# A change to a kernel

A Trainium2 kernel in raw Bass. Each change is traced through the code before it is run; then its result is given, and at the end why.

## The inputs

From the reference program:

~~~python
D_MODEL = 1024
BATCH = 1
SEQ = 512
DEPTH = 2
MEM_LEN = 256
EPS = 1e-6
N_EVEN = (DEPTH + 1) // 2
N_ODD = DEPTH // 2
HEAD_DIM = 64
SWA_Q_HEADS = (D_MODEL // 2) // HEAD_DIM
SWA_KV_HEADS = SWA_Q_HEADS // 4
WINDOW = 128
SWA_Q_COLS = SWA_Q_HEADS * HEAD_DIM
SWA_KV_COLS = SWA_KV_HEADS * HEAD_DIM
SWA_COLS = SWA_Q_COLS + 2 * SWA_KV_COLS
RWKV_HEADS = (D_MODEL // 2) // HEAD_DIM
RWKV_WIDTH = RWKV_HEADS * HEAD_DIM
RWKV_DECAY_RANK = 64
RWKV_A_RANK = 64
RWKV_GATE_RANK = 128
RWKV_COLS = 3 * RWKV_WIDTH + RWKV_DECAY_RANK + RWKV_A_RANK + RWKV_GATE_RANK
RWKV_LN_EPS = 64e-5
EVEN_IN_COLS = SWA_COLS + RWKV_COLS
EVEN_MIX_WIDTH = SWA_Q_COLS + RWKV_WIDTH
GLA_HEADS = 4
GLA_KEY_WIDTH = D_MODEL // 2
GLA_VAL_WIDTH = D_MODEL
GLA_DK = GLA_KEY_WIDTH // GLA_HEADS
GLA_DV = GLA_VAL_WIDTH // GLA_HEADS
GLA_GATE_RANK = 16
GLA_GATE_NORM = 16.0
GLA_CHUNK = 64
ODD_IN_COLS = 2 * GLA_KEY_WIDTH + 2 * GLA_VAL_WIDTH + GLA_GATE_RANK
XA_HEADS = 4
XA_HEAD_DIM = 128
~~~

The reference program's inputs, by name, type and shape:

~~~text
x: float32 [1, 512, 1024]
mem: float32 [1, 256, 1024]
norm_mix: float32 [2, 1024]
norm_xattn: float32 [2, 1024]
norm_moe: float32 [2, 1024]
norm_final: float32 [1024]
ev_w_in: float32 [1, 1024, 2560]
ev_sinks: float32 [1, 8]
ev_mu: float32 [1, 1792]
ev_w0: float32 [1, 512]
ev_w2: float32 [1, 64, 512]
ev_a0: float32 [1, 512]
ev_a2: float32 [1, 64, 512]
ev_g2: float32 [1, 128, 512]
ev_k_k: float32 [1, 512]
ev_k_a: float32 [1, 512]
ev_r_k: float32 [1, 8, 64]
ev_lnx_w: float32 [1, 512]
ev_lnx_b: float32 [1, 512]
ev_w_out: float32 [1, 1024, 1024]
od_w_in: float32 [1, 1024, 3088]
od_gate_up: float32 [1, 16, 512]
od_gate_b: float32 [1, 512]
od_onorm: float32 [1, 256]
od_w_out: float32 [1, 1024, 1024]
mem_norm: float32 [1024]
mem_wk: float32 [1024, 512]
mem_wv: float32 [1024, 512]
xa_wq: float32 [2, 1024, 512]
xa_wo: float32 [2, 512, 1024]
moe_w_group: float32 [2, 1024, 4]
moe_b_group: float32 [2, 4]
moe_w_expert: float32 [2, 1024, 32]
moe_b_expert: float32 [2, 32]
moe_w1: float32 [2, 32, 1024, 512]
moe_w3: float32 [2, 32, 1024, 512]
moe_w2: float32 [2, 32, 512, 1024]
~~~

## The kernel

This version passes the check below. Parts that the changes do not touch are left out, as marked.

~~~python
from contextlib import ExitStack
import concourse.bass as bass
from concourse import mybir
from concourse.alu_op_type import AluOpType as ALU
F32 = mybir.dt.float32
I32 = mybir.dt.int32
U32 = mybir.dt.uint32
ACT = mybir.ActivationFunctionType
AX = mybir.AxisListType
P = 128
SEQ, D, MEM = 512, 1024, 256
KD = D // P
TT = SEQ // P
MT = MEM // P
HD = 64
CH = 128
NCH = SEQ // CH
LEVELS = 7
EPS = 1e-6
GN_EPS = 64e-5
DECAY = 0.6065306597126334
GATE_NORM = 16.0
NEG = -1e30
NG, NE, NX = 4, 8, 32
NR = NG + NX
BLK = 64
NBLK = 52
NPAIR = NBLK // 2
MIN_TRIPS, MAX_TRIPS = SEQ * 2 // BLK // 2, 24
EXPERT = (3, 0)
FF = 512
PARAMS = {}
NPAR = 0
# ... lines 34 to 36 left out
    PARAMS[_name] = (NPAR, _n)
    NPAR += _n
LOADS = [("ev_q", 2), ("ev_kvx", 0), ("ev_r", 1), ("ev_k", 2), ("ev_v", 0), ("ev_o0", 1), ("ev_o1", 2),
# ... lines 40 to 43 left out
DMAS_OF = {"ev_q": 16, "ev_kvx": 2, "ev_o0": 3, "ev_o1": 3}
DONE = {"ev_q": ("proj_done", 4), "ev_kvx": ("proj_done", 8), "ev_r": ("proj_done", 12), "ev_k": ("proj_done", 16),
# ... lines 46 to 50 left out
PLAN_V = 5
def use_of(name):
    slot, loaded, former = dict(LOADS)[name], 0, None
    for n, sl in LOADS:
        if sl == slot:
            loaded += 16 * DMAS_OF.get(n, 1)
            if n == name:
                return slot, loaded, former
            former = DONE[n]
class Steps:
    def __init__(self, eng, sem):
        self.eng, self.sem, self.n, self.base = eng, sem, 0, 0
    def did(self, ins):
        ins.then_inc(self.sem, 1)
        self.n += 1
    def settle(self):
        self.eng.wait_ge(self.sem, self.base + self.n)
    def then(self, ins):
        self.did(ins)
        self.settle()
    def enter(self, i, per):
        self.outer, self.per = self.base + self.n, per
        self.base, self.n = i * per + self.outer, 0
    def leave(self, trips):
        assert self.n == self.per, (self.n, self.per)
        self.base, self.n = 0, self.outer + trips * self.per
def halves(ap, l):
    blocks = ap.rearrange("p (b h w) -> p b h w", h=2, w=1 << l)
    return blocks[:, :, 0, :], blocks[:, :, 1, :]
def trunk(nc, a, hrows, out):
    with ExitStack() as ctx:
        KB = 1024
        cursor = [16512]
        def sb(name, shape, dt=F32, at=None):
            size = 4
            for n in shape[1:]:
                size *= n
            if at is None:
                at = cursor[0]
                cursor[0] += -(-size // 32) * 32
            return nc.alloc_sbuf_tensor_at(name, shape, dt, offset=at, align_bytes=4)
        XT = sb("XT", [P, KD, SEQ])
        HT_AT = cursor[0]
        HT = sb("HT", [P, KD, SEQ])
        RING = cursor[0]
        W = [sb(f"W{i}", [P, 4096]) for i in range(6)]
        W8 = [w[:, :].rearrange("p (k n) -> p k n", k=8) for w in W]
        W4 = [w[:, :].rearrange("p (k n) -> p k n", k=4) for w in W]
        WORK = cursor[0]
        cursor[0] += 72 * KB
        ident = sb("ident", [P, P])
        ones = sb("ones", [P, P])
# ... lines 103 to 113 left out
        def col(name, k):
            c = PARAMS[name][0] + k
            return par[:, c:c + 1]
        xin = sb("xin", [P, TT, D], at=WORK + 8 * KB)
        prow = sb("prow", [NPAR, P], at=WORK)
        brow = sb("brow", [1, 80], at=WORK + KB)
# ... lines 120 to 125 left out
        SO = sb("SO", [P, 4, SEQ], at=WORK + 48 * KB)
# ... lines 127 to 136 left out
        AR = sb("AR", [P, 4, 2, CH], at=S3)
        BT = sb("BT", [P, 4, CH], at=S3 + 4 * KB)
        KT = sb("KT", [P, 4, CH], at=S3 + 6 * KB)
        TOK = sb("TOK", [P, 4, 512], at=S3 + 8 * KB)
        MA = sb("MA", [P, 4, 2, 2, CH], at=S3 + 16 * KB)
        MK = sb("MK", [P, 4, 2, 2, CH], at=S3 + 24 * KB)
        XI = [sb(f"XI{r}", [P, 4, CH], at=S3 + (32 + 8 * r) * KB) for r in range(2)]
        XJ = [sb(f"XJ{r}", [P, 4, CH], at=S3 + (34 + 8 * r) * KB) for r in range(2)]
        TL = [sb(f"TL{r}", [P, 4, CH], at=S3 + (36 + 8 * r) * KB) for r in range(2)]
        UL = [sb(f"UL{r}", [P, 4, CH], at=S3 + (38 + 8 * r) * KB) for r in range(2)]
        AKV = sb("AKV", [P, 512], at=HT_AT)
        WT = sb("WT", [P, 4, CH], at=HT_AT + 2 * KB)
        Us = sb("Us", [P, 4, 2, HD], at=HT_AT + 4 * KB)
        CS = sb("CS", [P, 4, CH], at=HT_AT + 6 * KB)
# ... lines 151 to 154 left out
        VC = sb("VC", [P, 4, CH], at=WORK + 68 * KB)
        Ep = sb("Ep", [P, 4, CH], at=WORK + 70 * KB)
        Epp = Dp
        RH = sb("RH", [P, 4, CH], at=WORK + 56 * KB)
# ... lines 159 to 252 left out
        act_ = [sb(f"act{b}", [P, 4, BLK], at=M3 + 18 * KB + KB * b) for b in range(2)]
        spread = sb("spread", [P, SEQ], at=M3 + 20 * KB)
        osb = sb("osb", [P, TT, D], at=WORK)
        ps = ctx.enter_context(nc.psum_tensor("ps", [P, 8, 512], F32))
        s = {n: ctx.enter_context(nc.semaphore(n)) for n in (
            "v_step", "a_step", "g_step",
            "consts", "par_in", "par_turned", "par_ready", "x_in", "x_turned", "lora_in",
            "xt_ready", "sq_ready", "sum_ready", "rstd_ready", "h_ready", "proj_done", "proj_taken", "res_done",
            "sm_scored", "sm_max", "sm_exp", "sm_norm", "sm_turned", "sm_pt", "sm_pv", "sm_out",
            "shifted", "pre_v", "pre_a", "pre_p", "post_v", "post_a", "post_p",
            "ck_cs", "ck_rh", "ck_sn", "ck_exp", "ck_el", "ck_vc", "ck_turned", "ck_tok", "ck_mat", "ck_masked", "ck_y", "ck_y_in", "ck_s",
            "iv_tl", "iv_u", "iv_ul", "iv_v", "iv_x", "akv_done", "akv_in", "wt_done", "wt_in", "u_done", "u_in",
            "g_cs", "g_exp", "g_scaled", "g_copied", "g_turned", "g_tok", "g_mat", "g_masked", "g_y", "g_sq", "g_sum", "g_ln", "g_rs",
# ... lines 266 to 271 left out
        w_loaded = [ctx.enter_context(nc.semaphore(f"w_loaded{i}")) for i in range(3)]
        w13_in, w2_in = ([ctx.enter_context(nc.semaphore(f"{n}{b}")) for b in range(2)] for n in ("w13_in", "w2_in"))
# ... lines 274 to 299 left out
            def load(name):
                slot, _, former = use_of(name)
                if former:
                    sp.wait_ge(s[former[0]], former[1])
                for dst, src in sources[name]:
                    if len(dst.shape) == 3 and len(src.shape) == 2:
                        src = src.rearrange("(k p) n -> p k n", p=P)
                    sp.dma_start(dst, src).then_inc(w_loaded[slot], 16)
            def load_expert(L, b, e, i, pairs):
                w1, w3, w2 = (a[k][L][e][0].rearrange("(k p) n -> p k n", p=P) for k in ("moe_w1", "moe_w3", "moe_w2"))
                if i is not None:
                    sp.wait_ge(s["hh_done"], i * 2 + (pairs * 2 + (b + L + 1)))
                sp.dma_start(W8[EXPERT[b]], w1).then_inc(w13_in[b], 16)
                sp.dma_start(W8[EXPERT[b] + 1], w3).then_inc(w13_in[b], 16)
                if i is not None:
                    sp.wait_ge(s["y_done"], i * 2 + (pairs * 2 + (b + L + 1)))
                sp.dma_start(W4[EXPERT[b] + 2], w2).then_inc(w2_in[b], 16)
            def experts(L, pairs):
                sp.wait_ge(s["plan_v"], PLAN_V * (L + 1))
                trips = sp.value_load(nit[0:1, 0:1], min_val=MIN_TRIPS, max_val=MAX_TRIPS)
                def block(b, i):
                    e = sp.value_load(bei[0:1, bass.ds(i * 2 + b, 1)], min_val=0, max_val=NX - 1)
                    load_expert(L, b, bass.ds(e, 1), None if isinstance(i, int) else i, pairs)
                block(1, 0)
                with sp.Fori(1, trips) as i:
                    block(0, i)
                    block(1, i)
                return trips
            def first_expert(L, pairs):
                sp.wait_ge(s["res_done"], 8 + 16 * L)
                load_expert(L, 0, slice(0, 1), None, pairs)
# ... lines 331 to 347 left out
        def _(pool):
            st = Steps(pool, s["g_step"])
            g = nc.gpsimd
            st.then(g.memset(ident[:, :], 0.0))
            st.then(g.affine_select(out=ident[:, :], in_=ident[:, :], compare_op=ALU.not_equal, fill=1.0, base=0,
                                    pattern=[[-1, P]], channel_multiplier=1))
            st.then(g.memset(ones[:, :], 1.0))
            st.then(g.memset(cst[:, 0:1], EPS))
            st.then(g.memset(cst[:, 1:2], GN_EPS))
            st.then(g.memset(pair[:, :], 0.0))
            for r in range(2):
                st.then(g.memset(pair[64 * r:64 * r + 64, 64 * r:64 * r + 64], 1.0))
            for v in range(2):
                st.then(g.memset(tri[:, v, :], 1.0))
                st.then(g.affine_select(out=tri[:, v, :], in_=tri[:, v, :], compare_op=ALU.is_ge, fill=0.0, base=v - 1,
                                        pattern=[[1, P]], channel_multiplier=-1))
# ... lines 364 to 379 left out
            st.then(g.memset(skT[:, 0:P], 0.0))
            g.memset(sv[:, 0, :], 0.0).then_inc(s["consts"], 1)
            def even():
                with pool.Fori(0, NCH) as c:
                    pool.wait_ge(s["pre_v"], 2)
                    pool.wait_ge(s["ck_turned"], c * 4 + 1)
                    g.tensor_copy(VC[:, :, :], Vt[:, :, bass.ds(c * CH, CH)]).then_inc(s["ck_vc"], 1)
                    pool.wait_ge(s["ck_el"], c + 1)
                    pool.wait_ge(s["ck_y_in"], c + 1)
                    pool.sem_inc(s["go"], 1)
                    g.tensor_copy(RH[:, :, :], AR[:, :, 1, :]).then_inc(s["ck_rh"], 1)
            def odd():
                pool.sem_inc(s["g_out"], 1)
                pool.wait_ge(s["proj_taken"], DONE["od_v1"][1])
                pool.wait_ge(s["g_scaled"], 1)
                def copy(c):
                    pool.wait_ge(s["g_added"], c + 1)
                    g.tensor_copy(gkc[c % 2][:, :, :], gk[:, :, c * CH:c * CH + CH])
                    g.tensor_copy(gvc[c % 2][:, :], gv[:, c, :]).then_inc(s["g_copied"], 1)
                copy(0)
                copy(1)
                for c in range(NCH):
                    y = HT[:, :, c * CH:c * CH + CH]
                    yh = y.rearrange("p (h u) t -> p h u t", u=2)
                    pool.wait_ge(s["g_rs"], c + 1)
                    g.tensor_tensor(yh, yh, grs[:, :, :].unsqueeze(2).broadcast_to([P, 4, 2, CH]), ALU.mult).then_inc(s["g_half"], 1)
                    pool.wait_ge(s["g_half"], c + 1)
                    g.tensor_tensor(y, y, og[:, :, c * CH:c * CH + CH], ALU.mult).then_inc(s["g_out"], 1)
                    if c + 2 < NCH:
                        copy(c + 2)
            def moe(L, pairs):
                pool.wait_ge(s["h_ready"], 8 * (4 + 3 * L))
                st.then(g.iota(io[:, :], pattern=[[1, SEQ]], base=0, channel_multiplier=0, allow_small_or_imprecise_dtypes=True))
                st.then(g.iota(io64[:, :], pattern=[[64, 8]], base=0, channel_multiplier=0, allow_small_or_imprecise_dtypes=True))
# ... lines 414 to 418 left out
                def gather(column):
                    st2.then(g.tensor_copy(idc[:, :], column))
                    pool.sem_inc(s["go"], 1)
                    g.indirect_dma_start(out=xg[:, :], out_offset=None, in_=hrows[:, :],
                                         in_offset=bass.IndirectOffsetOnAxis(ap=idc[:, :], axis=0)).then_inc(s["xg_in"], 16)
# ... lines 424 to 439 left out
        def _(act):
            st = Steps(act, s["a_step"])
# ... lines 442 to 459 left out
            def norm(src, squares, width, early=False):
                for q in range(4):
                    if early:
                        act.wait_ge(s["xt_ready"], n["xt"] - 6 + 2 * q)
                    sc.activation(squares[:, 2 * q:2 * q + 2, :], src[:, 2 * q:2 * q + 2, :], ACT.Square).then_inc(s["sq_ready"], 1)
                n["norm"] += 1
                act.wait_ge(s["sum_ready"], n["norm"])
                if n["norm"] > 1:
                    act.wait_ge(s["h_ready"], 8 * (n["norm"] - 1))
                inverse_root(rs[:, 0:width], ps[:, 7, 0:width], D, 0).then_inc(s["rstd_ready"], 1)
            def inverse_root(dst, src, count, eps, sem=None, value=None):
                ins = sc.activation(dst, src, ACT.Ln, bias=cst[:, eps:eps + 1], scale=1.0 / count)
                if sem is None:
                    st.then(ins)
                else:
                    ins.then_inc(sem, 1)
                    act.wait_ge(sem, value)
                return sc.activation(dst, dst, ACT.Exp, scale=-0.5)
            def take(dst, src=None, last=True, func=ACT.Copy, **k):
                act.wait_ge(s["proj_done"], n["proj"] + 1)
                if src is None:
                    src = ps[:, n["proj"] % 2, :]
                ins = sc.activation(dst, src, func, **k)
                if last:
                    ins.then_inc(s["proj_taken"], 1)
                    n["proj"] += 1
            def even():
# ... lines 487 to 492 left out
                def swa_exp(b):
                    act.wait_ge(s["sm_max"], b + 1)
                    for h in range(8):
                        sc.activation(sp[:, h, :], sp[:, h, :], ACT.Exp, bias=snm[:, h:h + 1], accum_out=sden[:, h:h + 1])
                    sc.activation(ses, ses, ACT.Exp).then_inc(s["sm_exp"], 1)
                def swa_pt(b):
                    act.wait_ge(s["sm_turned"], b + 1)
                    sc.activation(spT[:, :].rearrange("p (b n) -> p b n", b=4), ps[:, 4:8, :], ACT.Copy).then_inc(s["sm_pt"], 1)
                def swa_out(b):
                    act.wait_ge(s["sm_pv"], b + 1)
                    sc.activation(SO[:, :, b * P:b * P + P], ps[:, 2, :].rearrange("p (j q) -> p j q", j=4), ACT.Copy).then_inc(s["sm_out"], 1)
                tiles = [X2[:, 0, :], X2[:, 1, :]] + [t[:, j, :] for t in (Rt, Kt, Vt) for j in range(4)]
                mus = [12, 13] + list(range(12))
# ... lines 506 to 530 left out
                def decays(c):
                    act.wait_ge(s["ck_cs"], c + 1)
                    sc.activation(Ep[:, :, :], CS[:, :, :], ACT.Exp, scale=-DECAY)
                    sc.activation(Em[:, :, :], CS[:, :, :], ACT.Exp, scale=DECAY)
                    sc.activation(Epp[:, :, :], Dp[:, :, :], ACT.Exp, scale=-DECAY)
                    sc.activation(pc, mid, ACT.Exp, scale=-DECAY).then_inc(s["ck_exp"], 1)
                decays(0)
                with act.Fori(0, NCH) as c:
                    for k in range(4):
                        act.wait_ge(s["ck_turned"], c * 4 + (k + 2))
                        sc.activation(TOK[:, k, :], ps[:, k, :], ACT.Copy).then_inc(s["ck_tok"], 1)
                    act.wait_ge(s["akv_done"], c + 1)
                    sc.activation(AKV[:, :], ps[:, 3, :], ACT.Copy).then_inc(s["akv_in"], 1)
                    for l in range(LEVELS):
                        for r in range(2):
                            k = 2 * l + r
                            act.wait_ge(s["iv_u"], c * (2 * LEVELS) + (k + 1))
                            sc.activation((XI if l == 0 else UL)[r][:, :, :].rearrange("p j t -> p (j t)"), ps[:, r, :],
                                          ACT.Copy).then_inc(s["iv_ul"], 1)
                        if l == 2:
                            decays(c + 1)
                    act.wait_ge(s["wt_done"], c + 1)
                    sc.activation(WT[:, :, :].rearrange("p j t -> p (j t)"), ps[:, 7, :], ACT.Copy).then_inc(s["wt_in"], 1)
                    act.wait_ge(s["u_done"], c + 1)
                    sc.activation(Us[:, :, :, :].rearrange("p j r v -> p r j v"),
                                  ps[:, 0:2, 0:256].rearrange("p r (j v) -> p r j v", j=4), ACT.Copy).then_inc(s["u_in"], 1)
                    act.wait_ge(s["ck_y"], c + 1)
                    sc.activation(HT[:, 4:8, bass.ds(c * CH, CH)], ps[:, 4, :].rearrange("p (j t) -> p j t", j=4),
                                  ACT.Copy).then_inc(s["ck_y_in"], 1)
                act.wait_ge(s["post_v"], 3)
                sc.activation(KKt[:, :, :], HT[:, 4:8, :], ACT.Square).then_inc(s["post_a"], 1)
# ... lines 562 to 564 left out
            def cross(L):
                if L == 0:
                    act.wait_ge(s["xt_ready"], n["xt"] - 7)
                    act.dma_start(memin[:, :, :], a["mem"][0].rearrange("(t p) d -> p t d", p=P)).then_inc(s["mem_in"], 16)
                norm(XT, xsq, SEQ, early=True)
# ... lines 570 to 581 left out
                def exps(t):
                    act.wait_ge(s["sm_max"], off + t + 1)
                    for h in range(4):
                        q = 4 * (t % 2) + h
                        ins = sc.activation(xp[:, t % 2, h, :], ps[:, 4 + 2 * (t % 2) + h // 2, MEM * (h % 2):MEM * (h % 2) + MEM], ACT.Exp,
                                            bias=snm[:, q:q + 1], scale=P ** -0.5, accum_out=sden[:, q:q + 1])
                    ins.then_inc(s["sm_exp"], 1)
                exps(0)
                for t in range(TT):
                    if t + 1 < TT:
                        exps(t + 1)
                    act.wait_ge(s["sm_turned"], off + t + 1)
                    sc.activation(xpT[:, :, t * P:t * P + P], ps[:, 2:4, :].rearrange("p b (c q) -> p (b c) q", c=4), ACT.Copy).then_inc(s["sm_pt"], 1)
                for h in range(4):
                    act.wait_ge(s["sm_pv"], 4 + 4 * L + h + 1)
                    sc.activation(xo[:, h, :], ps[:, 4 + h, :], ACT.Copy).then_inc(s["sm_out"], 1)
                n["xt"] += 8
            def odd():
# ... lines 600 to 621 left out
                with act.Fori(0, NCH) as c:
                    act.wait_ge(s["g_turned"], c + 1)
                    sc.activation(gkt[:, :], ps[:, 0, :], ACT.Copy).then_inc(s["g_tok"], 1)
                    act.wait_ge(s["g_y"], c + 1)
                    y = ps[:, 2:4, :].rearrange("p b (k t) -> p (b k) t", k=4)
                    sc.activation(gsq[:, :, :], y, ACT.Square).then_inc(s["g_sq"], 1)
                    sc.activation(HT[:, :, bass.ds(c * CH, CH)], y, ACT.Copy).then_inc(s["g_sq"], 1)
                    act.wait_ge(s["g_sum"], c + 1)
                    act.wait_ge(s["g_out"], c + 1)
                    inverse_root(grs[:, :, :].rearrange("p h t -> p (h t)"), ps[:, 6, :], 256, 0, s["g_ln"], c + 1).then_inc(s["g_rs"], 1)
                n["xt"] += 8
            def moe(L, pairs):
# ... lines 634 to 636 left out
                for t in range(TT):
                    act.wait_ge(s["h_turned"], TT * L + t + 1)
                    sc.activation(hk[:, t, :].rearrange("p (b n) -> p b n", b=2), ps[:, 2 * (t % 2):2 * (t % 2) + 2, :], ACT.Copy).then_inc(s["h_taken"], 1)
                    act.wait_ge(s["h_taken"], TT * L + t + 1)
                    act.dma_start(hrows[t * P:t * P + P, :], hk[:, t, :]).then_inc(s["h_stored"], 16)
# ... lines 642 to 647 left out
                with act.Fori(0, trips) as i:
                    for b in range(2):
                        k = i * 2 + (pairs * 2 + b)
                        act.wait_ge(s["hh_done"], k + (L + 3))
                        sc.activation(hs[b][:, :], ps[:, 2 + b, :], ACT.Copy).then_inc(s["hs_in"], 1)
                        act.wait_ge(s["hs_turned"], k + 1)
                        sc.activation(sl[b][:, :, :], ps[:, 4, :].rearrange("p (f c) -> p f c", f=4)[:, :, 0:BLK], ACT.Silu).then_inc(s["sl_in"], 1)
# ... lines 655 to 667 left out
            for t in range(TT):
                act.wait_ge(s["f_turned"], t + 1)
                sc.activation(osb[:, t, :].rearrange("p (b n) -> p b n", b=2), ps[:, 2 * (t % 2):2 * (t % 2) + 2, :], ACT.Copy).then_inc(s["f_taken"], 1)
        @block.tensor
        def _(pe):
            te = nc.tensor
            n = {"proj": 0, "norm": 0, "h": 0, "xt": 8}
            def mm(o, l, r, first=True, last=True):
                return te.matmul(o, l, r, start=first, stop=last)
            for name, first in (("ck_turned", 1), ("hh_done", 1), ("y_done", 1), ("xg_turned", 1), ("g_added", 2)):
                pe.sem_inc(s[name], first)
            pe.wait_ge(s["consts"], 1)
            pe.wait_ge(s["x_in"], 16)
            for k in range(KD):
                for t in range(TT):
                    ins = te.transpose(ps[:, k, t * P:t * P + P], xin[:, t, k * P:k * P + P], ident[:, :])
                ins.then_inc(s["x_turned"], 1)
            pe.wait_ge(s["xt_ready"], 2)
            pe.wait_ge(s["par_in"], 16 * (len(PARAMS) + 5))
            te.transpose(ps[:, 0, 0:NPAR], prow[:, :], ident[0:NPAR, 0:NPAR]).then_inc(s["par_turned"], 1)
            mm(ps[:, 1, 0:80], ones[0:1, :], brow[0:1, :]).then_inc(s["par_turned"], 1)
            def norm(dst, width):
                pe.wait_ge(s["xt_ready"], n["xt"])
                if n["norm"]:
                    pe.wait_ge(s["rstd_ready"], n["norm"])
                for q in range(4):
                    pe.wait_ge(s["sq_ready"], 4 * n["norm"] + q + 1)
                    for k in (2 * q, 2 * q + 1):
                        ins = mm(ps[:, 7, 0:width], ones[:, :], dst[:, k, :], k == 0, k == KD - 1)
                ins.then_inc(s["sum_ready"], 1)
                n["norm"] += 1
            def normed(k):
                pe.wait_ge(s["h_ready"], 8 * (n["norm"] - 1) + k + 1)
            def project(o, pairs, first=False):
                if n["proj"] >= 2:
                    pe.wait_ge(s["proj_taken"], n["proj"] - 1)
                for k, (l, r) in enumerate(pairs):
                    if first:
                        normed(k)
                    ins = mm(o, l, r, k == 0, k == len(pairs) - 1)
                n["proj"] += 1
                ins.then_inc(s["proj_done"], 1)
            def bank():
                return ps[:, n["proj"] % 2, :]
            def weights(name):
                slot, loaded, _ = use_of(name)
                pe.wait_ge(w_loaded[slot], loaded)
                return slot
            def residual(tiles_of, count):
                for mt in range(KD):
                    if mt >= 2:
                        pe.wait_ge(s["xt_ready"], n["xt"] + mt - 1)
                    pairs = tiles_of(mt)
                    for k, (l, r) in enumerate(pairs):
                        ins = mm(ps[:, 2 + mt % 2, :], l, r, k == 0, k == len(pairs) - 1)
                    ins.then_inc(s["res_done"], 1)
                n["xt"] += 8
            def even():
                norm(HT, SEQ)
                slot = weights("ev_q")
                for j in range(4):
                    project(bank(), [(W8[slot][:, k, P * j:P * j + P], HT[:, k, :]) for k in range(KD)], first=j == 0)
                slot = weights("ev_kvx")
                project(bank(), [(W8[slot][:, k, 0:P], HT[:, k, :]) for k in range(KD)])
                pe.wait_ge(s["proj_taken"], n["proj"] - 1)
                for t in range(TT):
# ... lines 734 to 738 left out
                def scores(b):
                    pe.wait_ge(s["proj_taken"], 5 if b == 0 else 6)
                    if b:
                        pe.wait_ge(s["sm_pt"], b)
                    for j in range(4):
                        for g in range(2):
                            r = slice(64 * g, 64 * g + 64)
                            ins = mm(ps[:, 4 + 2 * g + j // 2, 256 * (j % 2):256 * (j % 2) + 256],
                                     sqT[r, j, b * P:b * P + P], skT[r, b * P:b * P + 2 * P])
                    ins.then_inc(s["sm_scored"], 1)
                def turn(b):
                    pe.wait_ge(s["sm_norm"], b + 1)
                    for i in range(16):
                        ins = te.transpose(ps[:, 4 + i // 4, P * (i % 4):P * (i % 4) + P], sp[:, i // 2, P * (i % 2):P * (i % 2) + P], ident[:, :])
                    ins.then_inc(s["sm_turned"], 1)
                def pv(b):
                    pe.wait_ge(s["sm_pt"], b + 1)
                    if b:
                        pe.wait_ge(s["sm_out"], b)
                    for j in range(4):
                        for g in range(2):
                            for half in range(2):
                                i = 2 * (4 * g + j) + half
                                ins = mm(ps[64 * g:64 * g + 64, 2, j * P:j * P + P], sv[:, b + half, 64 * g:64 * g + 64],
                                         spT[:, P * i:P * i + P], half == 0, half == 1)
                    ins.then_inc(s["sm_pv"], 1)
# ... lines 765 to 777 left out
                pv(3)
                pe.wait_ge(s["lora_in"], 48)
                pe.wait_ge(s["pre_a"], 1)
                for r in range(2):
# ... lines 782 to 787 left out
                with pe.Fori(0, NCH) as c:
# ... lines 789 to 807 left out
                    pe.wait_ge(s["ck_tok"], c * 4 + 4)
                    for j in range(4):
                        for r in range(2):
                            h = 64 * (2 * j + r)
                            ins = mm(ps[:, 3, h:h + 64], MK[:, j, r, 0, :], TOK[:, 3, h:h + 64])
                    ins.then_inc(s["akv_done"], 1)
                    for l in range(LEVELS):
                        for r in range(2):
                            k = 2 * l + r
                            pe.wait_ge(s["iv_tl"], c * (2 * LEVELS) + (k + 1))
                            if l == 1:
                                pe.wait_ge(s["iv_ul"], c * (2 * LEVELS) + (r + 1))
                            if l > 1:
                                pe.wait_ge(s["iv_x"], c * (2 * LEVELS - 2) + (k - 3))
                            for j in range(4):
                                o = ps[:, r, j * P:j * P + P]
                                if l == 0:
                                    ins = te.transpose(o, XJ[r][:, j, :], ident[:, :])
                                else:
                                    ins = mm(o, TL[r][:, j, :], XI[r][:, j, :])
                            ins.then_inc(s["iv_u"], 1)
                        if l == 0:
                            continue
                        for r in range(2):
                            k = 2 * l + r
                            pe.wait_ge(s["iv_ul"], c * (2 * LEVELS) + (k + 1))
                            for j in range(4):
                                if l < LEVELS - 1:
                                    mm(ps[:, 5 + r, j * HD:j * HD + HD], XJ[r][:, j, :], halves(UL[r][:, j, :], l)[0])
                                ins = mm(ps[:, (2, 4)[r], j * HD:j * HD + HD], UL[r][:, j, :], halves(XJ[r][:, j, :], l)[1])
                            ins.then_inc(s["iv_v"], 1)
                    for r in range(2):
                        pe.wait_ge(s["iv_x"], c * (2 * LEVELS - 2) + (2 * LEVELS - 3 + r))
                        for j in range(4):
                            h = 64 * (2 * j + r)
                            ins = mm(ps[64 * r:64 * r + 64, 7, j * P:j * P + P], TOK[:, 0, h:h + 64], XJ[r][:, j, :])
                    ins.then_inc(s["wt_done"], 1)
                    pe.wait_ge(s["akv_in"], c + 1)
                    pe.wait_ge(s["wt_in"], c + 1)
# ... lines 847 to 912 left out
                def scores(t):
                    if t >= 2:
                        pe.wait_ge(s["sm_exp"], off + t - 1)
                    for h in range(4):
                        ins = mm(ps[:, 4 + 2 * (t % 2) + h // 2, MEM * (h % 2):MEM * (h % 2) + MEM], xq[:, h, t * P:t * P + P], mkT[:, h, :])
                    ins.then_inc(s["sm_scored"], 1)
# ... lines 919 to 1023 left out
                def turn_rows(arrived):
                    pe.wait_ge(s["xg_in"], arrived)
                    for k in range(KD):
                        ins = te.transpose(ps[:, k // 4, P * (k % 4):P * (k % 4) + P], xg[:, k * P:k * P + P], ident[:, :])
                    ins.then_inc(s["xg_turned"], 1)
                def add_pair(free):
                    for k in range(KD):
                        free(k)
                        ins = mm(ps[:, (5, 7)[k % 2], :], ysb[:, k * P:k * P + P], spread[:, :])
                        ins.then_inc(s["added"], 1)
# ... lines 1034 to 1067 left out
                def taken(k):
                    if k >= 2:
                        pe.wait_ge(s["xt_ready"], n["xt"] + k - 1)
# ... lines 1071 to 1089 left out
        def _(dve):
# ... lines 1091 to 1093 left out
            def bcast(ap, shape):
                return ap.broadcast_to(shape)
# ... lines 1096 to 1098 left out
                ve.tensor_copy(XT[:, k, :], ps[:, k, :]).then_inc(s["xt_ready"], 1)
# ... lines 1100 to 1104 left out
            def norm(src, dst, width, gain, first):
                n["norm"] += 1
                dve.wait_ge(s["rstd_ready"], n["norm"])
                for k in range(KD):
                    ve.scalar_tensor_tensor(dst[:, k, :], src[:, k, :], col(gain, first + k), rs[:, 0:width], ALU.mult, ALU.mult).then_inc(s["h_ready"], 1)
            def residual():
                for mt in range(KD):
                    dve.wait_ge(s["res_done"], n["res"] + mt + 1)
                    ve.tensor_tensor(XT[:, mt, :], ps[:, 2 + mt % 2, :], XT[:, mt, :], ALU.add).then_inc(s["xt_ready"], 1)
                n["res"] += 8
            n["res"] = 0
            def even():
                dve.wait_ge(s["par_ready"], 1)
                norm(XT, HT, SEQ, "norm_mix", 0)
                def softmax(b):
# ... lines 1120 to 1129 left out
                    st.then(ve.reciprocal(srec, sden))
                    ve.tensor_tensor(sp[:, :, :], sp[:, :, :], bcast(srec.unsqueeze(2), [P, 8, 2 * P]), ALU.mult).then_inc(s["sm_norm"], 1)
                tiles = [X2[:, 0, :], X2[:, 1, :]] + [t[:, j, :] for t in (Rt, Kt, Vt) for j in range(4)]
                for i, dst in enumerate(tiles):
# ... lines 1134 to 1138 left out
                def cumulate(t):
                    for j in range(4):
                        ins = ve.tensor_tensor_scan(CS[:, j, :], ones[:, :], SGt[:, j, t], 0.0, ALU.mult, ALU.add)
                    st.then(ins)
                    st.then(ve.tensor_copy(mid.unsqueeze(2), CS[:, :, CH // 2 - 1:CH // 2]))
                    st.then(ve.tensor_tensor(CS[:, :, :], CS[:, :, :], bcast(mid.unsqueeze(2), [P, 4, CH]), ALU.subtract))
                    ve.tensor_tensor(Dp[:, :, :], CS[:, :, :], SGt[:, :, t], ALU.subtract).then_inc(s["ck_cs"], 1)
                def scale(t):
                    ve.tensor_tensor(AR[:, :, 1, :], Rt[:, :, t], Ep[:, :, :], ALU.mult)
                    ve.scalar_tensor_tensor(AR[:, :, 0, :], KKt[:, :, t], -1.0, Epp[:, :, :], ALU.mult, ALU.mult)
                    ve.tensor_tensor(BT[:, :, :], At[:, :, t], Em[:, :, :], ALU.mult)
                    ve.tensor_tensor(KT[:, :, :], Kt[:, :, t], Em[:, :, :], ALU.mult).then_inc(s["ck_el"], 1)
# ... lines 1151 to 1160 left out
                st.then(ve.tensor_tensor(At[:, :, :], At[:, :, :], KKt[:, :, :], ALU.mult))
                ve.memset(St[:, :, :], 0.0).then_inc(s["pre_v"], 1)
                dve.wait_ge(s["pre_v"], 2)
                dve.wait_ge(s["ck_exp"], 1)
                scale(slice(0, CH))
                with dve.Fori(0, NCH) as c:
                    st.enter(c, 9 + 2 * (LEVELS - 2))
                    following = bass.ds((c + 1) % NCH * CH, CH)
                    st.then(ve.tensor_copy(fc.unsqueeze(2), Ep[:, :, CH - 1:CH]))
                    st.then(ve.tensor_tensor(Sn[:, :, :], St[:, :, :], bcast(pc.unsqueeze(2), [P, 4, HD]), ALU.mult))
                    dve.sem_inc(s["ck_sn"], 1)
                    for x, dst in enumerate((MA, MK)):
                        for q in range(2):
# ... lines 1174 to 1178 left out
                                                 bcast(tri[:, :, :].rearrange("p x t -> p (x t)").unsqueeze(1), [P, 2, 2 * CH]),
                                                 ALU.mult).then_inc(s["ck_masked"], 1)
                    dve.wait_ge(s["ck_masked"], c * 8 + 8)
                    def masked(r, l):
                        return ve.tensor_tensor(TL[r][:, :, :] if l else XJ[r][:, :, :], MA[:, :, r, 0, :],
                                                bcast(level[:, l, :].unsqueeze(1), [P, 4, CH]), ALU.mult)
                    for r in range(2):
                        st.then(masked(r, 0))
                        ve.tensor_tensor(XJ[r][:, :, :], XJ[r][:, :, :], bcast(ident[:, :].unsqueeze(1), [P, 4, CH]), ALU.add).then_inc(s["iv_tl"], 1)
                    for r in range(2):
                        masked(r, 1).then_inc(s["iv_tl"], 1)
                    for l in range(1, LEVELS):
                        if l == 2:
                            cumulate(following)
                        if l == 4:
                            dve.wait_ge(s["ck_exp"], c + 2)
                            dve.wait_ge(s["ck_rh"], c + 1)
                            scale(following)
                        if l + 1 < LEVELS:
                            for r in range(2):
                                dve.wait_ge(s["iv_u"], c * (2 * LEVELS) + (2 * l + r + 1))
                                masked(r, l + 1).then_inc(s["iv_tl"], 1)
                        for r in range(2):
                            dve.wait_ge(s["iv_v"], c * (2 * LEVELS - 2) + (2 * l + r - 1))
                            if l == 1:
                                dve.wait_ge(s["iv_tl"], c * (2 * LEVELS) + (r + 1))
                                dve.wait_ge(s["iv_ul"], c * (2 * LEVELS) + (r + 1))
                            else:
                                dve.wait_ge(s["iv_x"], c * (2 * LEVELS - 2) + (2 * l + r - 3))
                            w = 1 << l
                            if l + 1 < LEVELS:
                                o = halves(XI[r][:, :, :].rearrange("p j t -> p (j t)"), l)[0]
                                st.then(ve.tensor_tensor(o, ps[:, 5 + r, 0:256].rearrange("p (b w) -> p b w", w=w), o, ALU.add))
                            o = halves(XJ[r][:, :, :].rearrange("p j t -> p (j t)"), l)[1]
                            ve.tensor_tensor(o, ps[:, (2, 4)[r], 0:256].rearrange("p (b w) -> p b w", w=w), o, ALU.add).then_inc(s["iv_x"], 1)
                    dve.wait_ge(s["ck_s"], c + 1)
                    st.then(ve.tensor_tensor(Sn[:, :, :], ps[:, 5, 0:4 * HD].rearrange("p (j v) -> p j v", j=4), Sn[:, :, :], ALU.add))
                    st.then(ve.tensor_tensor(St[:, :, :], Sn[:, :, :], bcast(fc.unsqueeze(2), [P, 4, HD]), ALU.mult))
                    st.leave(NCH)
                for j in range(4):
                    ins = ve.scalar_tensor_tensor(KKt[:, j, :], Rt[:, j, :], col("ev_r_k", j), Kt[:, j, :], ALU.mult, ALU.mult)
# ... lines 1220 to 1233 left out
            def cross(L):
# ... lines 1235 to 1238 left out
                def find_max(t):
                    q, p = slice(4 * (t % 2), 4 * (t % 2) + 4), 4 + 2 * (t % 2)
                    dve.wait_ge(s["sm_scored"], off + t + 1)
                    st.then(ve.tensor_reduce(smx[:, q], ps[:, p:p + 2, :].rearrange("p b (h k) -> p (b h) k", h=2), AX.X, ALU.max))
                    ve.tensor_scalar(snm[:, q], smx[:, q], -(P ** -0.5), None, ALU.mult).then_inc(s["sm_max"], 1)
                find_max(0)
                for t in range(TT):
# ... lines 1246 to 1249 left out
                    st.then(ve.reciprocal(srec[:, q], sden[:, q]))
                    ve.tensor_tensor(xp[:, t % 2, :, :], xp[:, t % 2, :, :], bcast(srec[:, q].unsqueeze(2), [P, 4, MEM]), ALU.mult).then_inc(s["sm_norm"], 1)
                residual()
            def odd():
# ... lines 1254 to 1264 left out
                st.then(ve.tensor_copy(mids, cs[:, :, CH // 2 - 1:CH // 2]))
                ve.tensor_tensor(cs, cs, bcast(mids, [P, 4 * NCH, CH]), ALU.subtract).then_inc(s["g_cs"], 1)
                dve.wait_ge(s["g_exp"], 1)
                ve.memset(gnext[:, :, :], 1.0)
# ... lines 1269 to 1376 left out
                def take_rows(turned):
                    dve.wait_ge(s["xg_turned"], turned)
                    ve.tensor_copy(xgT[:, :, :], ps[:, 0:2, :].rearrange("p b (k c) -> p (b k) c", k=4)).then_inc(s["xgT_in"], 1)
# ... lines 1380 to 1395 left out
                    ve.tensor_tensor(XT[:, k, :], ps[:, (5, 7)[k % 2], :], XT[:, k, :], ALU.add).then_inc(s["xt_ready"], 1)
# ... lines 1397 to 1404 left out
_INS = ["x", "mem", "norm_mix", "norm_xattn", "norm_moe", "norm_final", "ev_w_in", "ev_sinks", "ev_mu", "ev_w0", "ev_w2",
# ... lines 1406 to 1408 left out
def kernel(**inputs):
# ... lines 1410 to 1415 left out
    for name in _INS:
        arr = _np.ascontiguousarray(inputs[name])
        arrays[f"in_{name}"] = arr
        args[name] = nc.dram_tensor(f"in_{name}", arr.shape, _mybir.dt.from_np(arr.dtype), kind="ExternalInput").ap()
    hrows = nc.dram_tensor("hrows", (SEQ, D), F32, kind="Internal").ap()
    out = nc.dram_tensor("out_0", (1, SEQ, D), F32, kind="ExternalOutput").ap()
# ... lines 1422 to 1425 left out
~~~

## The check

Each version is built for the chip and then run in the instruction-level simulator with its race detector on. The run must end, and the outputs must be finite and agree with the reference within bounds. A version can fail by a data race, a semaphore race, a deadlock, NaN or inf, wrong values, a read of memory that it has not written, or a refusal by the build. The simulator fills memory that was never written with NaN and refuses most reads of bytes that still belong to an earlier tile.

## Change 1, to the kernel above

~~~diff
--- before.py
+++ after.py
@@ -16,6 +16,7 @@
 CH = 128
 NCH = SEQ // CH
 LEVELS = 7
+SQUARE = 5
 EPS = 1e-6
 GN_EPS = 64e-5
 DECAY = 0.6065306597126334
@@ -256,7 +257,7 @@
         ps = ctx.enter_context(nc.psum_tensor("ps", [P, 8, 512], F32))
         s = {n: ctx.enter_context(nc.semaphore(n)) for n in (
             "v_step", "a_step", "g_step",
-            "consts", "par_in", "par_turned", "par_ready", "x_in", "x_turned", "lora_in",
+            "ident_in", "consts", "par_in", "par_turned", "par_ready", "x_in", "x_turned", "lora_in",
             "xt_ready", "sq_ready", "sum_ready", "rstd_ready", "h_ready", "proj_done", "proj_taken", "res_done",
             "sm_scored", "sm_max", "sm_exp", "sm_norm", "sm_turned", "sm_pt", "sm_pv", "sm_out",
             "shifted", "pre_v", "pre_a", "pre_p", "post_v", "post_a", "post_p",
@@ -352,6 +353,7 @@
             st.then(g.affine_select(out=ident[:, :], in_=ident[:, :], compare_op=ALU.not_equal, fill=1.0, base=0,
                                     pattern=[[-1, P]], channel_multiplier=1))
             st.then(g.memset(ones[:, :], 1.0))
+            pool.sem_inc(s["ident_in"], 1)
             st.then(g.memset(cst[:, 0:1], EPS))
             st.then(g.memset(cst[:, 1:2], GN_EPS))
             st.then(g.memset(pair[:, :], 0.0))
@@ -541,12 +543,10 @@
                         sc.activation(TOK[:, k, :], ps[:, k, :], ACT.Copy).then_inc(s["ck_tok"], 1)
                     act.wait_ge(s["akv_done"], c + 1)
                     sc.activation(AKV[:, :], ps[:, 3, :], ACT.Copy).then_inc(s["akv_in"], 1)
-                    for l in range(LEVELS):
+                    for l in range(1, LEVELS):
                         for r in range(2):
-                            k = 2 * l + r
-                            act.wait_ge(s["iv_u"], c * (2 * LEVELS) + (k + 1))
-                            sc.activation((XI if l == 0 else UL)[r][:, :, :].rearrange("p j t -> p (j t)"), ps[:, r, :],
-                                          ACT.Copy).then_inc(s["iv_ul"], 1)
+                            act.wait_ge(s["iv_u"], c * (2 * LEVELS - 2) + (2 * l + r - 1))
+                            sc.activation(UL[r][:, :, :].rearrange("p j t -> p (j t)"), ps[:, r, :], ACT.Copy).then_inc(s["iv_ul"], 1)
                         if l == 2:
                             decays(c + 1)
                     act.wait_ge(s["wt_done"], c + 1)
@@ -676,16 +676,12 @@
                 return te.matmul(o, l, r, start=first, stop=last)
             for name, first in (("ck_turned", 1), ("hh_done", 1), ("y_done", 1), ("xg_turned", 1), ("g_added", 2)):
                 pe.sem_inc(s[name], first)
-            pe.wait_ge(s["consts"], 1)
+            pe.wait_ge(s["ident_in"], 1)
             pe.wait_ge(s["x_in"], 16)
             for k in range(KD):
                 for t in range(TT):
                     ins = te.transpose(ps[:, k, t * P:t * P + P], xin[:, t, k * P:k * P + P], ident[:, :])
                 ins.then_inc(s["x_turned"], 1)
-            pe.wait_ge(s["xt_ready"], 2)
-            pe.wait_ge(s["par_in"], 16 * (len(PARAMS) + 5))
-            te.transpose(ps[:, 0, 0:NPAR], prow[:, :], ident[0:NPAR, 0:NPAR]).then_inc(s["par_turned"], 1)
-            mm(ps[:, 1, 0:80], ones[0:1, :], brow[0:1, :]).then_inc(s["par_turned"], 1)
             def norm(dst, width):
                 pe.wait_ge(s["xt_ready"], n["xt"])
                 if n["norm"]:
@@ -724,6 +720,11 @@
                 n["xt"] += 8
             def even():
                 norm(HT, SEQ)
+                pe.wait_ge(s["xt_ready"], 2)
+                pe.wait_ge(s["par_in"], 16 * (len(PARAMS) + 5))
+                te.transpose(ps[:, 0, 0:NPAR], prow[:, :], ident[0:NPAR, 0:NPAR]).then_inc(s["par_turned"], 1)
+                mm(ps[:, 1, 0:80], ones[0:1, :], brow[0:1, :]).then_inc(s["par_turned"], 1)
+                pe.wait_ge(s["consts"], 1)
                 slot = weights("ev_q")
                 for j in range(4):
                     project(bank(), [(W8[slot][:, k, P * j:P * j + P], HT[:, k, :]) for k in range(KD)], first=j == 0)
@@ -811,33 +812,24 @@
                             h = 64 * (2 * j + r)
                             ins = mm(ps[:, 3, h:h + 64], MK[:, j, r, 0, :], TOK[:, 3, h:h + 64])
                     ins.then_inc(s["akv_done"], 1)
-                    for l in range(LEVELS):
+                    for l in range(1, LEVELS):
                         for r in range(2):
-                            k = 2 * l + r
-                            pe.wait_ge(s["iv_tl"], c * (2 * LEVELS) + (k + 1))
-                            if l == 1:
-                                pe.wait_ge(s["iv_ul"], c * (2 * LEVELS) + (r + 1))
-                            if l > 1:
-                                pe.wait_ge(s["iv_x"], c * (2 * LEVELS - 2) + (k - 3))
+                            k = 2 * (l - 1) + r
+                            pe.wait_ge(s["iv_x"], c * (2 * LEVELS) + (k + 1))
+                            pe.wait_ge(s["iv_tl"], c * (2 * LEVELS - 2) + (k + 1))
                             for j in range(4):
-                                o = ps[:, r, j * P:j * P + P]
-                                if l == 0:
-                                    ins = te.transpose(o, XJ[r][:, j, :], ident[:, :])
-                                else:
-                                    ins = mm(o, TL[r][:, j, :], XI[r][:, j, :])
+                                ins = mm(ps[:, r, j * P:j * P + P], TL[r][:, j, :], XI[r][:, j, :])
                             ins.then_inc(s["iv_u"], 1)
-                        if l == 0:
-                            continue
                         for r in range(2):
-                            k = 2 * l + r
-                            pe.wait_ge(s["iv_ul"], c * (2 * LEVELS) + (k + 1))
+                            k = 2 * (l - 1) + r
+                            pe.wait_ge(s["iv_ul"], c * (2 * LEVELS - 2) + (k + 1))
                             for j in range(4):
-                                if l < LEVELS - 1:
+                                if l == SQUARE:
                                     mm(ps[:, 5 + r, j * HD:j * HD + HD], XJ[r][:, j, :], halves(UL[r][:, j, :], l)[0])
                                 ins = mm(ps[:, (2, 4)[r], j * HD:j * HD + HD], UL[r][:, j, :], halves(XJ[r][:, j, :], l)[1])
                             ins.then_inc(s["iv_v"], 1)
                     for r in range(2):
-                        pe.wait_ge(s["iv_x"], c * (2 * LEVELS - 2) + (2 * LEVELS - 3 + r))
+                        pe.wait_ge(s["iv_x"], c * (2 * LEVELS) + (2 * LEVELS - 1 + r))
                         for j in range(4):
                             h = 64 * (2 * j + r)
                             ins = mm(ps[64 * r:64 * r + 64, 7, j * P:j * P + P], TOK[:, 0, h:h + 64], XJ[r][:, j, :])
@@ -1164,7 +1156,7 @@
                 dve.wait_ge(s["ck_exp"], 1)
                 scale(slice(0, CH))
                 with dve.Fori(0, NCH) as c:
-                    st.enter(c, 9 + 2 * (LEVELS - 2))
+                    st.enter(c, 13 + 2 * SQUARE - 2)
                     following = bass.ds((c + 1) % NCH * CH, CH)
                     st.then(ve.tensor_copy(fc.unsqueeze(2), Ep[:, :, CH - 1:CH]))
                     st.then(ve.tensor_tensor(Sn[:, :, :], St[:, :, :], bcast(pc.unsqueeze(2), [P, 4, HD]), ALU.mult))
@@ -1182,12 +1174,16 @@
                     def masked(r, l):
                         return ve.tensor_tensor(TL[r][:, :, :] if l else XJ[r][:, :, :], MA[:, :, r, 0, :],
                                                 bcast(level[:, l, :].unsqueeze(1), [P, 4, CH]), ALU.mult)
+                    def flat(x):
+                        return x[:, :, :].rearrange("p j t -> p (j t)")
                     for r in range(2):
                         st.then(masked(r, 0))
-                        ve.tensor_tensor(XJ[r][:, :, :], XJ[r][:, :, :], bcast(ident[:, :].unsqueeze(1), [P, 4, CH]), ALU.add).then_inc(s["iv_tl"], 1)
+                        st.then(ve.tensor_tensor(XJ[r][:, :, :], XJ[r][:, :, :], bcast(ident[:, :].unsqueeze(1), [P, 4, CH]), ALU.add))
+                        ve.transpose(flat(XI[r]), flat(XJ[r])).then_inc(s["iv_x"], 1)
                     for r in range(2):
                         masked(r, 1).then_inc(s["iv_tl"], 1)
                     for l in range(1, LEVELS):
+                        k = 2 * (l - 1)
                         if l == 2:
                             cumulate(following)
                         if l == 4:
@@ -1196,21 +1192,21 @@
                             scale(following)
                         if l + 1 < LEVELS:
                             for r in range(2):
-                                dve.wait_ge(s["iv_u"], c * (2 * LEVELS) + (2 * l + r + 1))
+                                dve.wait_ge(s["iv_u"], c * (2 * LEVELS - 2) + (k + r + 1))
                                 masked(r, l + 1).then_inc(s["iv_tl"], 1)
                         for r in range(2):
-                            dve.wait_ge(s["iv_v"], c * (2 * LEVELS - 2) + (2 * l + r - 1))
-                            if l == 1:
-                                dve.wait_ge(s["iv_tl"], c * (2 * LEVELS) + (r + 1))
-                                dve.wait_ge(s["iv_ul"], c * (2 * LEVELS) + (r + 1))
-                            else:
-                                dve.wait_ge(s["iv_x"], c * (2 * LEVELS - 2) + (2 * l + r - 3))
+                            dve.wait_ge(s["iv_v"], c * (2 * LEVELS - 2) + (k + r + 1))
+                            dve.wait_ge(s["iv_x"], c * (2 * LEVELS) + (k + r + 1))
                             w = 1 << l
-                            if l + 1 < LEVELS:
-                                o = halves(XI[r][:, :, :].rearrange("p j t -> p (j t)"), l)[0]
+                            if l == SQUARE:
+                                o = halves(flat(XI[r]), l)[0]
                                 st.then(ve.tensor_tensor(o, ps[:, 5 + r, 0:256].rearrange("p (b w) -> p b w", w=w), o, ALU.add))
-                            o = halves(XJ[r][:, :, :].rearrange("p j t -> p (j t)"), l)[1]
-                            ve.tensor_tensor(o, ps[:, (2, 4)[r], 0:256].rearrange("p (b w) -> p b w", w=w), o, ALU.add).then_inc(s["iv_x"], 1)
+                            o = halves(flat(XJ[r]), l)[1]
+                            ins = ve.tensor_tensor(o, ps[:, (2, 4)[r], 0:256].rearrange("p (b w) -> p b w", w=w), o, ALU.add)
+                            if l < SQUARE:
+                                st.then(ins)
+                                ins = ve.transpose(flat(XI[r]), flat(XJ[r]))
+                            ins.then_inc(s["iv_x"], 1)
                     dve.wait_ge(s["ck_s"], c + 1)
                     st.then(ve.tensor_tensor(Sn[:, :, :], ps[:, 5, 0:4 * HD].rearrange("p (j v) -> p j v", j=4), Sn[:, :, :], ALU.add))
                     st.then(ve.tensor_tensor(St[:, :, :], Sn[:, :, :], bcast(fc.unsqueeze(2), [P, 4, HD]), ALU.mult))
~~~

### Trace

1. The diff in order.
   - `SQUARE = 5` is added.
   - Semaphore `ident_in` is added; Pool increments it after the `ident` and `ones` writes.
   - ACT: the level-0 copy into `XI` goes. Levels 1..6 copy banks 0/1 to `UL`, with `iv_u` at 12 per chunk.
   - PE start: it waits on `ident_in` in place of `consts`. The `par_turned` pair moves behind `norm(HT, SEQ)`, followed by the `consts` wait.
   - PE inverse: the level-0 transpose goes. `iv_x` becomes 14 per chunk and `iv_tl` 12. Banks 5/6 are written only at level 5.
   - DVE: `ve.transpose` from `XJ` to `XI` after level 0 and levels 1..4. The step count is `13 + 2 * SQUARE - 2`.

2. Is the step count right? Per chunk: `fc` and `Sn` make 2. Two masks and two identity adds make 4, total 6. `cumulate` has three `st.then`, total 9. Levels 1..4 have one `st.then(ins)` for each of two r, total 17. Level 5 has two `XI` adds, total 19. The last `Sn` and `St` give 21. The constant is 13 + 10 - 2 = 21, so `leave` agrees.

3. Is a Vector transpose of a [128, 512] tile the right operation? The Trainium skill's VectorE page says it transposes only 32×32 blocks, each independently, SBUF to SBUF. `XJ` after level 0 is identity plus one masked level, so it is block diagonal with blocks of 2. Level l merges blocks to size 2^(l+1), reaching 32 after level 4. Every nonzero then lies in a diagonal 32×32 block, and the others hold zeros. Transposing each block where it stands equals the full 128×128 transpose for each j, since 128 is a multiple of 32. After level 5 blocks are 64 wide, and there `if l == SQUARE:` updates `XI` by the former matmul and add. Level 6 reads that `XI` and needs no further update. Values agree, and both operands are fp32 in SBUF.

4. `iv_x` by number. Per chunk there are 2 initial increments plus 2 for each of levels 1..6, or 14. Level l, side r is number 2l + r + 1. PE at level l waits for 2(l-1) + r + 1: level 1 waits for 1 and 2, the initial transposes; level 4 waits for 7 and 8, level 3's results; level 6 waits for 11 and 12, level 5's. The last product waits for 13 + r, level 6's results. For c = 3 the base is 42, matching three chunks. Only DVE increments it, in r order.

5. `iv_tl`: 2 for level 1 and 2 for each of levels 2..6, or 12. PE waits for 2(l-1) + r + 1, which is level l's mask. `iv_u`, `iv_ul` and `iv_v` each count 12. ACT's `2 * l + r - 1` is 1 at level 1 and 12 at the last. DVE's `k + r + 1` for `iv_u` is the current level, so PE has finished reading `TL[r]` before the next mask overwrites it. All match.

6. Can `ve.transpose` write `XI` while PE reads it, or read unfinished `XJ`? DVE waits for `iv_v` of the same level and side. PE issues that product after `iv_ul`, which follows `iv_u`, the product that read `XI`. The `XJ` add is settled through `st.then` before the transpose reads it. The next `XJ` add waits for the transpose's `iv_x`. At chunk start the earlier readers of `XI` and `XJ` lie before `ck_s`. DVE's level-5 add to `XI[r]` waits for 9 + r, level 4's transpose. No gap here.

7. PSUM after the removed level 0: PE's first write to banks 0/1 still follows `ck_tok` at c*4 + 4, so ACT has read those banks. It also waits for `iv_x`, which DVE raises after `ck_masked`. A later level writes bank r only after `iv_x` of the previous level, hence after ACT's `iv_ul`. Banks 5/6 at level 5 are read under that level's `iv_v`. The removed ACT write to `XI` took with it DVE's level-1 `iv_ul` wait, which protected only that write.

8. Start of the kernel. `pool.sem_inc(s["ident_in"], 1)` follows `st.then` of `ones`, which settles, so `ident` and `ones` have landed. PE's `norm` reads `ones` and writes bank 7 after `xt_ready` 8, with the banks drained. The moved pair reads `prow` and `brow` under `par_in` and writes banks 0 and 1, already drained. The first projections into them wait on `h_ready`, which DVE raises after `par_ready`.

9. Does moving `par_turned` form a cycle? PE's `norm` needs `sq_ready` from ACT and `xt_ready` from DVE. The reader of `par_turned` lies in left-out lines. DVE consuming it after its eight `XT` copies would give no cycle; ACT consuming it before its squares would. The printed lines show no such ACT wait.

10. Does ACT read `cst` in order? `inverse_root` has `bias=cst[:, eps:eps + 1]` after `sum_ready`. PE formerly waited on `consts` before raising that; now it does so only afterwards. `cst[:, 0:1]` is written after `ident_in`, so the path through PE no longer covers it. A wait by ACT itself would have to stand in the left-out opening of its block or of `even`; neither is printed. This stays open. Pool's other constants reach their users through PE's `consts` wait before the projections.

11. Weighing: the inverse closes on counts, block structure and buffer reuse. Its riskiest new access is the transpose into `XI`, closed by `dve.wait_ge(s["iv_v"], c * (2 * LEVELS - 2) + (k + r + 1))` and the settled `XJ` add. The remaining hazard is a possible data race on `cst`, with a lesser doubt about the `par_turned` reader; both hang on unprinted lines, and no printed line establishes a fault. The forecast is a pass, with moderate confidence.

Verdict before the run: it passes the check (chance of passing: 62 in 100).

### Result

The version failed with a data race.

~~~text
RaceCondition: Single-core race (core 0)
READ(cst_66) without proper synchronization with prior op WRITE(cst_66) which is Pool instruction #9, but this READ is only synchronized with Pool instructions through #8.
Prior Instruction I-474 :  PL Memset out=[dt.float32@cst_66_set:[[2, 128], [1, 1]]] mode=Const constant=897988541  update:S[g_step]++1
Current Instruction I-769 : ACT Activation wait:S[sum_ready]>=1 out=[dt.float32@rs_68_set:[[512, 128], [1, 512]]] in=[dt.float32@ps_set+3584:[[4096, 128], [1, 512]], dt.float32@cst_66_set:[[2, 128], [1, 1]], 0.0009765625, 0] func=ActivationFunctionType.Ln  update:S[a_step]++1
~~~

## Trying a fix

Step 10 found it. ACT's I-769 (Ln, `sum_ready`>=1) reads `cst_66`, ordered only through Pool #8; Pool #9, I-474, writes EPS (897988541 is 1e-6's bit pattern) after `ident_in`. Raising `ident_in` after both `cst` memsets restores PE's chain without waiting for `consts`.

~~~diff
--- before.py
+++ after.py
@@ -354,7 +354,7 @@
                                     pattern=[[-1, P]], channel_multiplier=1))
             st.then(g.memset(ones[:, :], 1.0))
-            pool.sem_inc(s["ident_in"], 1)
             st.then(g.memset(cst[:, 0:1], EPS))
             st.then(g.memset(cst[:, 1:2], GN_EPS))
+            pool.sem_inc(s["ident_in"], 1)
             st.then(g.memset(pair[:, :], 0.0))
             for r in range(2):
~~~

Each memset settles through `st.then` before `ident_in` rises, so PE's wait, and hence `sum_ready`, now orders the `cst` writes before ACT's read. No count or space changes, and no wait is added. Left-out readers of `par_turned` may still use another Pool constant before `consts`, and the inverse may hide a later fault. The earlier counts argue for a pass. Chance of passing: 77 in 100.

The patched version passed the check.

The run confirms that raising `ident_in` after both `cst` memsets cures the race: the whole program now passes, the inverse and the moved `par_turned` pair included, though it was not run on a chip. The two memsets no longer overlap PE's first transposes, which read no `cst`. A wait in ACT before its first `inverse_root` would be another place. The forecast's doubts about left-out readers and a hidden later fault did not show.

## Why change 1 failed

The rule, from the message: a read on one engine must be ordered after another engine's write by a chain of waits, and a signal carries only what precedes it. In the first kernel `pe.wait_ge(s["consts"], 1)` stood before the first transpose, so everything behind `sum_ready` followed both `cst` memsets.

The Trainium skill's big-picture page calls engines independent and unsynchronised access a real hazard. On a chip nothing orders the pair, yet Pool's memset has the input load, transposes, squares and sums in which to land. Whether a stale bias would ever be read is not run.

The trace in hindsight. Step 10 found the exact pair and the lost path: "so the path through PE no longer covers it." It then left it open on the thought that ACT might wait for itself in unprinted lines. Step 11 turned that into "no printed line establishes a fault" and forecast a pass. Nothing printed supported such a wait. The printed `norm` and `inverse_root` in ACT wait on `sum_ready`, on `h_ready` after the first norm, on `xt_ready` when `early` is set, and on ACT's own steps or a semaphore passed in, none of which Pool raises on the path of the first norm. The open item should have ranked as the forecast.

The other doubt, the `par_turned` cycle of step 9, did not show: the patched version keeps that order and ran to the end. The counts in steps 2, 4 and 5 recount correctly: 21 steps, 14 `iv_x` and 12 `iv_tl` per chunk. The patched version keeps the inverse as the change wrote it.

To carry over. When a start-up wait is replaced by an earlier signal, list every buffer written between the two signals and follow each reader on every engine, including those ordered only through the waiting engine. If the printed chain to a reader is lost, do not credit an unseen wait.
